# A change to a kernel

A Trainium2 kernel in Tile. Each change is traced through the code before it is run; then its result is given, and at the end why.

## The inputs

From the reference program:

~~~python
D_MODEL = 1024
BATCH = 1
SEQ = 1024
DEPTH = 1
DEC_BATCH = 1
DEC_SEQ = 32
PAST_LEN = 512
CHUNK = 64
Q_BLOCK = 128
PLE_DIM = 256
EPS = 1e-6
A_HEADS = D_MODEL // 128
A_DIM = 64
A_VDIM = 2 * A_DIM
R_HEADS = D_MODEL // 128
R_DK = 64
R_DV = 128
ROPE_BASE = 10000.0
D_FF = -(-8 * D_MODEL // (3 * 256)) * 256
IN_WIDTHS = (
    A_HEADS * 2 * A_DIM,
    A_HEADS * 2 * A_DIM,
    A_HEADS * A_VDIM,
    R_HEADS * R_DK,
    R_HEADS * R_DK,
    R_HEADS * R_DV,
    R_HEADS * R_DV,
    D_MODEL,
    D_MODEL,
)
IN_WIDTH = sum(IN_WIDTHS)
kernel_name = "diffattn_retention_gated_stream_step"
_drawn_inputs = setup_inputs
def setup_inputs(seed: int = 0) -> dict:
    key = jax.random.key(seed)
    ks = jax.random.split(key, 24)
    f32 = jnp.float32
    def nrm(k, shape, s):
        return jax.random.normal(k, shape, f32) * s
    def gain(k, shape):
        return 1.0 + 0.02 * jax.random.normal(k, shape, f32)
    return {
        "x_prompt": nrm(ks[0], (BATCH, SEQ, D_MODEL), 1.0),
        "x_sample": nrm(ks[1], (DEC_BATCH, DEC_SEQ, D_MODEL), 1.0),
        "cache_attn_k": nrm(ks[2], (DEPTH, DEC_BATCH, PAST_LEN, A_HEADS, 2 * A_DIM), 1.0),
        "cache_attn_v": nrm(ks[3], (DEPTH, DEC_BATCH, PAST_LEN, A_HEADS, A_VDIM), 1.0),
        "state_ret": nrm(ks[4], (DEPTH, DEC_BATCH, R_HEADS, R_DK, R_DV), 0.5),
        "p_prompt": nrm(ks[5], (DEPTH, BATCH, SEQ, PLE_DIM), 1.0),
        "p_sample": nrm(ks[6], (DEPTH, DEC_BATCH, DEC_SEQ, PLE_DIM), 1.0),
        "w_in": nrm(ks[7], (DEPTH, D_MODEL, IN_WIDTH), D_MODEL ** -0.5),
        "g_mix_norm": gain(ks[8], (DEPTH, D_MODEL)),
        "g_q_norm": gain(ks[9], (DEPTH, A_DIM)),
        "g_k_norm": gain(ks[10], (DEPTH, A_DIM)),
        "lam_q": nrm(ks[11], (DEPTH, 2, A_DIM), 0.1),
        "lam_k": nrm(ks[12], (DEPTH, 2, A_DIM), 0.1),
        "g_sub_norm": gain(ks[13], (DEPTH, A_VDIM)),
        "g_ret_norm": gain(ks[14], (DEPTH, R_HEADS, R_DV)),
        "w_o": nrm(ks[15], (DEPTH, D_MODEL, D_MODEL), D_MODEL ** -0.5),
        "g_ffn_norm": gain(ks[16], (DEPTH, D_MODEL)),
        "w_ff_gate": nrm(ks[17], (DEPTH, D_MODEL, D_FF), D_MODEL ** -0.5),
        "w_ff_up": nrm(ks[18], (DEPTH, D_MODEL, D_FF), D_MODEL ** -0.5),
        "w_ff_down": nrm(ks[19], (DEPTH, D_FF, D_MODEL), D_FF ** -0.5),
        "g_ple_norm": gain(ks[20], (DEPTH, D_MODEL)),
        "w_ple": nrm(ks[21], (DEPTH, PLE_DIM, D_MODEL), PLE_DIM ** -0.5),
        "w_ple_gate": nrm(ks[22], (DEPTH, D_MODEL, D_MODEL), D_MODEL ** -0.5),
    }
def setup_inputs(seed=0):
    import zlib
    import numpy as np
    out = dict(_drawn_inputs(seed))
    spreads = {}
    factors = {'g_q_norm': 6.523,
     'lam_k': 8.0,
     'g_sub_norm': 6.88,
     'g_ret_norm': 8.0,
     'g_ffn_norm': 4.478,
     'g_ple_norm': 8.0}
    for name, (base, spread) in spreads.items():
        noise = np.random.default_rng([zlib.crc32(name.encode()), seed]).standard_normal(out[name].shape)
        drawn = base * np.exp(spread * noise) if base else spread * noise
        out[name] = __import__('jax').numpy.asarray(drawn.astype(out[name].dtype))
    for name, factor in factors.items():
        out[name] = (out[name] * factor).astype(out[name].dtype)
    return out
~~~

## The kernel

This version passes the check below. Parts that the changes do not touch are left out, as marked.

~~~python
import math
from contextlib import ExitStack
import numpy as np
import concourse.bass as bass
import concourse.bass_isa as bass_isa
import concourse.tile as tile
from concourse import mybir
from concourse._compat import with_exitstack
F32 = mybir.dt.float32
F16 = mybir.dt.float16
BF16 = mybir.dt.bfloat16
I32 = mybir.dt.int32
AF = mybir.ActivationFunctionType
ALU = mybir.AluOpType
AX = mybir.AxisListType
PSUM = bass.MemoryType.PSUM
ABSMAX = bass_isa.ReduceOp.absmax
P = 128
D = 1024
KD = D // P
T = 1056
TP = 1024
TS = 32
NT = 9
H = 8
FF = 2816
NF = FF // P
PAST = 512
CH = 352
NCH = 3
NW = 4
WIDTH = (352, 352, 176, 176)
START = (0, 352, 704, 880)
NS = 13
EPS = 1e-6
LAM_INIT = 0.8 - 0.6 * math.exp(-0.3 * 0)
NEG = -3.0e38
LAG = 4
NQ = 6
FAR = 4
MARGIN = 0.3
def _f(x):
    return float(x)
LAT = 0.13
def V(n, f=1.0, x=0.0):
    return {"V": 0.07 + x + f * n / 960.0}
def S(n, x=0.0):
    return {"S": 0.1 + x + n / 1200.0}
def G(n, x=0.0):
    return {"G": 0.15 + x + 0.0021 * n}
def M(us):
    return {"M": us}
def DM(mb):
    return {"D": mb * 2.9}
def either(*ds):
    out = {}
    for d in ds:
        out.update(d)
    return out
class Flow:
    def __init__(self, buffers):
        self.free = {e: 0.0 for e in "MVSGD"}
        self.buffers = {k: [0.0] * n for k, n in buffers.items()}
        self.waiting = {k: [] for k in buffers}
        self.events, self.sleepers = {}, {}
        self.ready, self.n, self.now = [], 0, 0.0
    def add(self, gen, prio=0, at=None):
        self.n += 1
        self._step([gen, prio, self.n, self.now if at is None else at, None, False], None)
    def _step(self, c, value):
        while True:
# ... lines 72 to 86 left out
            if kind == "get":
                pool = self.buffers[key]
                if not pool:
                    self.waiting[key].append(c)
                    return
                t = min(pool)
                pool.remove(t)
                c[3] = max(c[3], t + LAT)
# ... lines 95 to 112 left out
            elif kind == "prio":
                c[1] = key
            elif kind == "delay":
                c[3] += key
            elif kind == "wait":
# ... lines 118 to 121 left out
    def run(self):
        while self.ready:
            best = None
            for c in self.ready:
                for e, us in c[4].items():
                    start = max(c[3], self.free[e])
                    k = (start + 0.0 if len(c[4]) == 1 else start + 0.3 * us, c[1], c[2])
                    if best is None or k < best[0]:
                        best = (k, c, e, start, us)
            _, c, e, start, us = best
            self.ready.remove(c)
            self.free[e] = start + us
            c[3] = start + us + (0.0 if e == "M" else LAT)
            self._step(c, e)
        assert not self.sleepers and not any(self.waiting.values())
def iter_later(key, us):
    yield ("delay", us)
    yield ("put", key)
def drain(gen):
    spec = next(gen, None)
    while spec is not None:
        try:
            spec = gen.send(next(iter(spec)) if isinstance(spec, dict) else None)
        except StopIteration:
            return
# ... lines 147 to 173 left out
):
    nc = tc.nc
    DT = tc.tile_pool
# ... lines 177 to 179 left out
    pw_d = dram.tile([KD, P, T], F32, name="pw_d")
    x1_d = dram.tile([KD, P, T], F32, name="x1_d")
    mix_d = dram.tile([H, P, 2, T], F16, name="mix_d")
    a_d = dram.tile([NF - NS, P, 2, T], F16, name="a_d")
    def sm(n, tag, bufs=2, dt=F32):
        return small.tile([P, n], dt, tag=tag, name=tag, bufs=bufs)
    def p2of(out, src, n, tag, norm=False):
        c = sm(n, tag + "c")
        yield V(n)
        nc.vector.tensor_scalar(out=c, in0=src, scalar1=1e-6 if tag == "gn" else 1e-36 if norm else 1e-18,
                                scalar2=1e36 if norm else 1e18, op0=ALU.max, op1=ALU.min)
        yield V(n)
        if norm:
            nc.vector.tensor_scalar(out=out.bitcast(I32), in0=c.bitcast(I32), scalar1=1, scalar2=0x7F800000,
                                    op0=ALU.logical_shift_right, op1=ALU.bitwise_and)
            return
        nc.vector.tensor_scalar(out=out.bitcast(I32), in0=c.bitcast(I32), scalar1=0x7F800000,
                                scalar2=None, op0=ALU.bitwise_and)
    cst_sb = const.tile([P, 3, P], F32, name="cst_sb")
    id32 = cst_sb[:, 0, :]
    cmask = cst_sb[:, 1, :]
    ones32 = cst_sb[:, 2, :]
    ones16 = ones32.bitcast(BF16).rearrange("p (c t) -> p c t", t=2)[:, :, 1]
    neghalf = const.tile([P, 4], F32, name="neghalf")
    nc.vector.memset(neghalf, -0.5)
    gcol_sb = const.tile([P, 3, KD], F32, name="gcol_sb")
    gS = const.tile([P, 3, KD], F32, name="gS")
    gd = const.tile([P, 3], F32, name="gd")
    mixun = const.tile([P, H], F32, name="mixun")
# ... lines 209 to 211 left out
    def stage():
        return stg.tile([P, 2 * T], F32, tag="st", name="st")
    def wtile():
        return wpool.tile([P, 3 * NF * P], F16, tag="w", name="w")
    def spread_max(amax, n, tag, at_bank=None):
        if at_bank is None:
            yield ("wait", "id")
        key, pool = at_bank or ("o", ps_o)
        yield ("get", key)
        yield M(0.1)
        pt = pool.tile([P, 512], F32, tag=key, name="mt")
        nc.tensor.transpose(out=pt[0:n, 0:P], in_=amax, identity=id32)
        yield V(P)
        mc = sm(1, tag + "mc")
# ... lines 226 to 228 left out
        else:
            yield V(n)
            row = sm(n, tag + "mr")[0:n]
            nc.vector.tensor_scalar(out=row, in0=id32[0:n, 0:n], scalar1=mc[0:n], scalar2=None, op0=ALU.mult)
        yield M(0.1)
        nc.tensor.matmul(out=pt[:, P:P + n], lhsT=ones32[0:n], rhs=row, start=True, stop=True)
        return pt[:, P:P + n]
    def weight_scale(amax, n, gi, tag, pool=True, norm=False, total=False, at_bank=None):
        p2 = sm(n, tag + "p2", 3)
        if total:
            if at_bank is None:
                yield ("wait", "id")
            key, psum = at_bank or ("o", ps_o)
            yield ("get", key)
            yield M(0.06)
            ps = psum.tile([P, 512], F32, tag=key, name="mt")[:, 0:1]
# ... lines 245 to 270 left out
    def weight_scale_now(amax, n, gi, tag):
        g = weight_scale(amax, n, gi, tag)
        try:
            while True:
                next(g)
        except StopIteration as e:
            return e.value
    pending = []
    def step():
        if pending:
            pending.pop(0)()
    def norm_steps(acc, dg, tag, split, late=0, W=CH):
        pending.extend([lambda: None] * late)
        B = W // 4
        box = []
        def first():
            ps = pss.tile([P, 512], F32, tag="ss", name="ss")
# ... lines 288 to 299 left out
        def second():
            ps, d = box
            nc.tensor.matmul(out=ps[:, 0:W], lhsT=ones32[0:B], rhs=d[0:B], start=True, stop=True)
            split(ps[:, 0:W])
        pending.extend((first, second))
    def split_x(g, xhi, xlo, xf, k, rs, gi):
        nc.vector.scalar_tensor_tensor(out=g, in0=xf, scalar=gS[:, gi, k:k + 1], in1=rs, op0=ALU.mult, op1=ALU.mult)
        nc.scalar.copy(xhi, g)
        eng = nc.gpsimd if k % 2 else nc.vector
        eng.tensor_tensor(out=xlo, in0=g, in1=xhi, op=ALU.subtract)
    def square_sum(pool, xf, k0, k1, acc, W=CH):
        for k in range(k0, k1):
            sq = acc if k == 0 else pool.tile([P, W], F32, tag="sq", name="sq")
            nc.scalar.activation(sq, xf(k), AF.Square)
            if k:
                nc.vector.tensor_tensor(out=acc, in0=acc, in1=sq, op=ALU.add)
    ENG = {"V": nc.vector, "S": nc.scalar, "G": nc.gpsimd}
    def copy(e, out, in_):
        (nc.scalar.copy if e == "S" else ENG[e].tensor_copy)(out, in_)
    at = [0]
    def load_block_steps(src, w, b, gi, tag, rowf, out, tail=False, due=None, late=None, hold=None):
        yield ("get", "st")
        st = stage()[:, 0:KD * 256].rearrange("p (k c) -> p k c", k=KD)
# ... lines 323 to 395 left out
    def mm3(ps, wh, wl, ah, al, first, last):
        nc.tensor.matmul(out=ps, lhsT=wh, rhs=ah, start=first, stop=False)
        nc.tensor.matmul(out=ps, lhsT=wh, rhs=al, start=False, stop=False)
        nc.tensor.matmul(out=ps, lhsT=wl, rhs=ah, start=False, stop=last)
    def pair_tile():
        return wtile()[:, 0:KD * 1024].rearrange("p (k a c) -> p k a c", k=KD, a=2), [None, None]
    def load_pair(srcs, gi, tag, rowf=None):
        w, d = pair_tile()
        for b in range(2):
            drain(load_block_steps(srcs[b], w, b, gi, tag, rowf, d, True))
        return w, d
    with ExitStack() as pa:
        xh = xh_pool.tile([P, KD, 2, T], F16, tag="xh", name="xh")
        ca = pa.enter_context(DT(name="ca", bufs=1))
        xs = ca.tile([P, KD, 2 * TS], F16, name="xs")
        id16 = ca.tile([P, P], F16, name="id16")
        mrow = ca.tile([P, P], BF16, name="mrow")
        nc.vector.memset(mrow, 0.0)
        nc.vector.memset(mrow[0:1, 0:64], 1.0)
        mneg = ca.tile([P, 64], BF16, name="mneg")
        nc.vector.memset(mneg, 0.0)
        nc.vector.memset(mneg[0:1], NEG)
        dec_sb = ca.tile([P, H, 2], F32, name="dec_sb")
        gqk = ca.tile([P, 2, P], F32, name="gqk")
        qkp2 = ca.tile([P, 2], F32, name="qkp2")
        scs = ca.tile([P, 1], F32, name="scs")
        kun = ca.tile([P, 1], F32, name="kun")
        kbound = ca.tile([P, 1], F32, name="kbound")
        lam = ca.tile([P, 1], F32, name="lam")
        nlam = ca.tile([P, 1], F32, name="nlam")
        lsc = ca.tile([P, 1], F32, name="lsc")
        lun = ca.tile([P, 1], F32, name="lun")
        gsub = ca.tile([P, P], F32, name="gsub")
        mb_a = ca.tile([P, 1], F32, name="mb_a")
        hp = pa.enter_context(DT(name="hp", bufs=1))
        wk = pa.enter_context(DT(name="wk", bufs=2))
# ... lines 432 to 434 left out
        ps_o = pa.enter_context(DT(name="ps_o", bufs=3, space=PSUM))
        cs_sb = hp.tile([P, NT, 2, 32], F32, name="cs_sb")
        kT = hp.tile([P, 4, T], F16, name="kT")
        vh = hp.tile([P, NT, 2, P], F16, name="vh")
        oa = hp.tile([P, NQ, P], F32, name="oa")
        qk = hp.tile([P, NQ, P], F32, name="qk")
        qz = [hp.tile([P, P], F32, name="qz%d" % j) for j in range(2)]
        for j in range(2):
            nc.gpsimd.memset(qz[j][64:128], 0.0)
        S2 = hp.tile([P, 2, P], F32, name="S2")
        nc.gpsimd.memset(S2[64:128], 0.0)
        s02 = hp.tile([P, 2, P], F32, name="s02")
        suz = hp.tile([P, 4, P], F32, name="suz")
# ... lines 448 to 452 left out
        gsc = ca.tile([P, 3], F32, name="gsc")
# ... lines 454 to 470 left out
        def const_c():
            yield DM(0.2)
            nc.sync.dma_start(out=cst_sb, in_=cst)
            yield ("delay", 2.0)
            yield ("set", "id")
            yield ("wait", ("x", 0))
            yield V(P)
            nc.vector.tensor_copy(id16, id32)
        def const_g():
# ... lines 480 to 483 left out
            for j in range(2):
# ... lines 485 to 487 left out
                pt = ps_o.tile([P, 512], F32, tag="o", name="t")
# ... lines 489 to 493 left out
        def const_b():
# ... lines 495 to 497 left out
            rows_sb = wk.tile([P, 3, P], F32, tag="th", name="th").rearrange("p a c -> p (a c)")
            lam_sb = wk.tile([P, 2, P], F32, tag="z", name="z", bufs=3)
# ... lines 500 to 565 left out
        def norm_x(i):
            R = P if i < NT - 1 else TS
# ... lines 568 to 583 left out
            sq = pp_.tile([P, 1024], F32, tag="p", name="xsq")
# ... lines 585 to 599 left out
            for b in range(2):
                yield ("get", "o")
                yield M(0.45)
                pt = ps_o.tile([P, 512], F32, tag="o", name="t").rearrange("p (b c) -> p b c", b=4)[:, :, 0:R]
                for k in range(4):
                    nc.tensor.transpose(out=pt[:, k], in_=xf[0:R, (4 * b + k) * P:(4 * b + k + 1) * P], identity=id32[0:R, 0:R])
                if b:
                    yield ("put", "xc")
                    xdone.append(i)
                    if len(xdone) == NT:
                        yield ("put", "w")
                ks = slice(4 * b, 4 * b + 4)
                hi, lo = [xh[:, ks, a, i * P:i * P + P] if i < NT - 1 else xs[:, ks, a * TS:(a + 1) * TS] for a in range(2)]
                g = yield either(S(4 * R), V(4 * R))
                copy(g, hi, pt)
                yield V(4 * R)
                nc.vector.tensor_tensor(out=lo, in0=pt, in1=hi, op=ALU.subtract)
                yield ("put", "o")
            yield ("set", ("x", i))
        def project(w, ps, i, s):
# ... lines 620 to 631 left out
            for g in range(4):
                yield M(0.44)
                gs = slice(g * P, g * P + P)
                c0 = g * 2 * TS
                for k in range(KD):
                    last = k == KD - 1
                    for a in (1, 0) if last else (0, 1):
                        nc.tensor.matmul(out=ps[:, c0:c0 + (2 - a) * TS], lhsT=w[:, k, a, gs], rhs=xs[:, k, 0:(2 - a) * TS],
                                         start=(k == 0 and a == 0), stop=(last and a == 0))
        def fold(i, ps):
# ... lines 642 to 645 left out
            su = wk.tile([P, 4, TS], F32, tag="su", name="su", bufs=1)
            psv = ps[:, 0:8 * TS].rearrange("p (g a c) -> p g a c", g=4, a=2)
            nc.scalar.copy(su, psv[:, :, 1])
            yield V(P)
            nc.vector.tensor_tensor(out=suz[:, :, 0:TS], in0=psv[:, :, 0], in1=su, op=ALU.add)
            yield M(0.5)
            for g in range(4):
                nc.tensor.transpose(out=ps[:, g * P:g * P + P], in_=suz[:, g], identity=id32)
            yield ("put", "su")
            return ps, "pj"
        def rms_small(ss, R, n, tag):
            yield G(0, 0.5 + 0.2 * n)
            r = sm(n, tag + "r", 6)
            nc.gpsimd.tensor_scalar(out=ss[0:R], in0=ss[0:R], scalar1=EPS, scalar2=None, op0=ALU.add)
            nc.gpsimd.tensor_tensor(out=r[0:R], in0=ss[0:R], in1=neghalf[0:R, 0:n], op=ALU.pow)
            return r
        def prep_head_a(h, w, e):
# ... lines 663 to 670 left out
            gr = hp.tile([P, P], F32, tag="grn", name="grn", bufs=2)
# ... lines 672 to 679 left out
        def cache_steps(h, dA, e):
# ... lines 681 to 686 left out
            nc.sync.dma_start(out=vc, in_=cv[h])
            yield ("delay", 6.0)
            am = sm(2, "cam")
            due = h * NT + NT - 1
            yield ("get", "p")
            sq = pp_.tile([P, 1024], F32, tag="p", name="csq").bitcast(BF16)
            for m, (n, src) in enumerate(((1024, st[:, 0:1024]), (512, st[:, 1024:1536]))):
                yield ("prio", 2 if due - at[0] > FAR else -2)
                yield S(n, 0.24)
                nc.scalar.activation(sq[:, 0:n], src, AF.Square, accum_out=am[:, m:m + 1])
            yield ("put", "p")
            yield ("get", "o")
            yield M(0.06)
            pt = ps_o.tile([P, 512], F32, tag="o", name="mt")[:, 0:2]
# ... lines 701 to 729 left out
            kcs = hp.tile([P, 4, PAST], F16, tag="kcs", name="kcs")
            vcs = hp.tile([P, 4, 2, P], F16, tag="vcs", name="vcs")
            for m in range(2):
                yield ("prio", 2 if due - at[0] > FAR else -2)
                yield S(512, 0.08)
                nc.scalar.activation(kcs[:, m], kc[:, m], AF.Copy, scale=s[:, 0:1])
                yield V(512, 1.0, 0.06)
                nc.vector.scalar_tensor_tensor(out=kcs[:, 2 + m], in0=kc[:, m], scalar=s[:, 0:1], in1=kcs[:, m],
                                               op0=ALU.mult, op1=ALU.subtract)
            yield S(512, 0.08)
            nc.scalar.activation(vcs[:, :, 0], vc, AF.Copy, scale=s[:, 1:2])
            yield V(512, 1.0, 0.06)
            nc.vector.scalar_tensor_tensor(out=vcs[:, :, 1], in0=vc, scalar=s[:, 1:2], in1=vcs[:, :, 0],
                                           op0=ALU.mult, op1=ALU.subtract)
            e.update(kcs=kcs, vcs=vcs, sc=sc, kre=kre, do_s=do_s, vsc=vsc)
            yield ("put", "st")
            yield ("set", ("cache", h))
        def attend(key, i, R, q4, sblocks, masked, vblocks, NK, sc_ap, do_ap):
            pm, Z = [], sm(2, "Z", 6)
            nm = sm(2, "nm", 6)
            nb = sm(2, "nb", 6)
            for ms in ((0, 1),) if NK <= 512 else ((0,), (1,)):
                yield ("get", "sc")
                yield M(len(ms) * (2 * NK / 2400.0 + 0.03))
                ps = ps_s.tile([P, 1024], F32, tag="sc", name="sc")
                for m in ms:
# ... lines 756 to 761 left out
                if m:
                    yield ("put", "q4")
                    yield ("set", ("s",) + key)
                yield V(NK * len(ms))
                mc = slice(ms[0], m + 1)
                pv = ps[0:R, 0:512 * len(ms)].rearrange("p (m c) -> p m c", m=len(ms))[:, :, 0:NK] if NK <= 512 else ps[0:R, 0:NK]
                nc.vector.tensor_reduce(out=nm[0:R, mc], in_=pv, axis=AX.X, op=ALU.max, negate=True)
                g = yield either(V(1, 1.0, 0.06), G(1, 0.2))
                ENG[g].tensor_scalar(out=nb[0:R, mc], in0=nm[0:R, mc], scalar1=sc_ap[0:R], scalar2=None, op0=ALU.mult)
                for m in ms:
                    yield ("get", "p")
                    yield S(NK, 0.14)
                    pt = pp_.tile([P, 1024], F32, tag="p", name="p")
                    if NK % P and not m:
                        nc.gpsimd.memset(pt[:, NK:NK + P - NK % P], 0.0)
                    p0 = 512 * ms.index(m)
                    nc.scalar.activation(pt[0:R, 0:NK], ps[0:R, p0:p0 + NK], AF.Exp, bias=nb[0:R, m:m + 1], scale=sc_ap[0:R],
                                         accum_out=Z[0:R, m:m + 1])
                    pm.append(pt)
                yield ("put", "sc")
            yield V(2)
            rz = sm(2, "rz", 6)
            nc.vector.reciprocal(rz[0:R], Z[0:R])
            yield V(1, 1.0, 0.06)
            cz = sm(1, "cz", 6)
            nc.vector.scalar_tensor_tensor(out=cz[0:R], in0=rz[0:R, 1:2], scalar=nlam[0:R], in1=Z[0:R, 0:1],
                                           op0=ALU.mult, op1=ALU.mult)
            p0, p1 = pm[0][0:R, 0:NK], pm[1][0:R, 0:NK]
            yield V(NK, 1.0, 0.06)
            nc.vector.scalar_tensor_tensor(out=p0, in0=p1, scalar=cz[0:R], in1=p0, op0=ALU.mult, op1=ALU.add)
            yield ("put", "p")
            yield V(1)
            dz = sm(1, "dz", 6)
            nc.vector.tensor_tensor(out=dz[0:R], in0=rz[0:R, 0:1], in1=do_ap[0:R], op=ALU.mult)
            nb_ = len(vblocks)
            yield ("get", "aT")
            aT = wk.tile([P, 2, 8, P], F16, tag="aT", name="aT")
            for j0 in range(0, nb_, 4):
                js = range(j0, min(j0 + 4, nb_))
                yield ("get", "o")
                yield M(0.107 * len(js))
                pt = ps_o.tile([P, 512], F32, tag="o", name="t").rearrange("p (b c) -> p b c", b=4)
                for j in js:
                    n = vblocks[j][0]
                    nc.tensor.transpose(out=pt[0:n, j - j0, 0:R], in_=pm[0][0:R, j * P:j * P + n], identity=id32[0:R, 0:R])
                if js[-1] == nb_ - 1:
                    yield ("put", "p")
                n, nj = vblocks[js[-1]][0], len(js)
                hi = aT[0:n, 0, j0:j0 + nj, 0:R]
                g = yield either(S(nj * R, 0.05), V(nj * R, 1.0, 0.06))
                if g == "S":
                    nc.scalar.activation(hi, pt[0:n, 0:nj, 0:R], AF.Copy, scale=lsc[0:n])
                else:
                    nc.vector.tensor_scalar(out=hi, in0=pt[0:n, 0:nj, 0:R], scalar1=lsc[0:n], scalar2=None, op0=ALU.mult)
                yield V(nj * R, 1.0, 0.06)
                nc.vector.scalar_tensor_tensor(out=aT[0:n, 1, j0:j0 + nj, 0:R], in0=pt[0:n, 0:nj, 0:R], scalar=lsc[0:n], in1=hi,
                                               op0=ALU.mult, op1=ALU.subtract)
                yield ("put", "o")
            yield ("get", "o")
            yield M(0.165 * nb_)
            po = ps_o.tile([P, 512], F32, tag="o", name="po")[0:R, 0:P]
            for j in range(nb_):
                n, v_hi, v_lo = vblocks[j]
                nc.tensor.matmul(out=po, lhsT=aT[0:n, 0, j, 0:R], rhs=v_hi, start=(j == 0), stop=False)
                nc.tensor.matmul(out=po, lhsT=aT[0:n, 0, j, 0:R], rhs=v_lo, start=False, stop=False)
            for j in range(nb_):
                n, v_hi, v_lo = vblocks[j]
                nc.tensor.matmul(out=po, lhsT=aT[0:n, 1, j, 0:R], rhs=v_hi, start=False, stop=(j == nb_ - 1))
            yield ("put", "aT")
            yield ("set", ("av",) + key)
            u = key[0] * NT + i
# ... lines 833 to 836 left out
            of = wk.tile([P, P], F32, tag="of", name="of")
            nc.scalar.activation(of[0:R], po, AF.Copy, scale=dz[0:R])
            yield ("put", "o")
            yield S(P, 0.0)
            sq = wk.tile([P, P], F32, tag="sqj", name="sqj", bufs=1)
            ss = sm(1, "oss", 6)
            nc.scalar.activation(sq[0:R], of[0:R], AF.Square, scale=_f(P ** -0.5), accum_out=ss[0:R])
            r = yield from rms_small(ss, R, 1, "oa")
            yield V(P, 1.0, 0.06)
# ... lines 846 to 848 left out
        def rotary(h, i, R, zr):
# ... lines 850 to 853 left out
            ta = wk.tile([P, 2, 2, 32], F32, tag="ta", name="ta")
# ... lines 855 to 857 left out
            tb = wk.tile([P, 2, 2, 32], F32, tag="tb", name="tb")
            sinb = cs_sb[0:R, i, 1].unsqueeze(1).unsqueeze(1).broadcast_to([R, 2, 2, 32])
            nc.gpsimd.tensor_tensor(out=tb[0:R], in0=zrv[0:R], in1=sinb, op=ALU.mult)
            yield G(64)
            nc.gpsimd.tensor_tensor(out=qkv[0:R, :, 0], in0=ta[0:R, :, 0], in1=tb[0:R, :, 1], op=ALU.subtract)
            yield G(64)
            nc.gpsimd.tensor_tensor(out=qkv[0:R, :, 1], in0=ta[0:R, :, 1], in1=tb[0:R, :, 0], op=ALU.add)
        def values(h, i, R, ps, kv, zr, dA, e, buf, key):
            yield ("prio", -1)
            t0 = i * P
            yield S(P, 0.05)
            nc.scalar.activation(kv[0:R, 1], ps[0:R, 256:384], AF.Copy, scale=dA[1][0:R])
            if h and i < NT - 1:
                yield ("wait", ("av", h - 1, NT - 2))
            vs_ = _f(2.0 ** -20) if i < NT - 1 else e["vsc"][0:R]
            yield S(P)
            nc.scalar.activation(vh[0:R, i, 0], ps[0:R, 256:384], AF.Copy, scale=vs_)
            for b in range(2):
                yield S(64, 0.05)
                nc.scalar.activation(zr[0:R, 64 - 64 * b:128 - 64 * b], ps[0:R, 384 + 64 * b:448 + 64 * b], AF.Copy,
                                     scale=e["ddec"][0:R, b:b + 1])
            yield V(P)
            nc.vector.scalar_tensor_tensor(out=vh[0:R, i, 1], in0=ps[0:R, 256:384], scalar=vs_, in1=vh[0:R, i, 0],
                                           op0=ALU.mult, op1=ALU.subtract)
            yield ("put", buf)
            yield ("prio", 1)
# ... lines 884 to 887 left out
        def unit_a(h, i, ps, dA, e):
            R, RT = P, P if i < NT - 1 else TS
# ... lines 890 to 897 left out
            z = wk.tile([P, 2, P], F32, tag="z", name="z", bufs=3)
            nc.scalar.activation(z[0:R], ps[0:R, 0:256], AF.Copy, scale=dA[0][0:R])
            yield ("get", "kv")
            kv = wk.tile([P, 2, P], F32, tag="kv", name="kv", bufs=3)
# ... lines 902 to 904 left out
            zr = wk.tile([P, P], F32, tag="zr", name="zr")
# ... lines 906 to 910 left out
            sq = wk.tile([P, 4, 64], F32, tag="sqz", name="sqz")
            nc.scalar.activation(sq[0:R], zg[0:R], AF.Square, scale=0.125)
            yield V(256)
            ss = sm(4, "qss", 6)
            nc.vector.tensor_reduce(out=ss[0:R], in_=sq[0:R], axis=AX.X, op=ALU.add)
            yield ("put", "sqz")
            r = yield from rms_small(ss, R, 4, "qk")
            g = yield either(G(256), V(256))
            ENG[g].tensor_tensor(out=zg[0:R], in0=zg[0:R], in1=r[0:R].unsqueeze(2).broadcast_to([R, 4, 64]), op=ALU.mult)
            g = yield either(G(256), V(256))
            ENG[g].tensor_tensor(out=z[0:R], in0=z[0:R], in1=gqk[0:R], op=ALU.mult)
            yield ("wait", ("v", h, i))
            yield G(128)
            nc.gpsimd.tensor_tensor(out=kv[0:R, 0], in0=z[0:R, 1], in1=kun[0:R].broadcast_to([R, P]), op=ALU.mult)
            nc.sync.dma_start(out=kvo[h, t0:t0 + RT], in_=kv[0:RT])
            yield ("later", ("kv", 3.0))
            if i == NT - 1:
# ... lines 928 to 931 left out
            st = wk.tile([P, 6, 2, 64], F16, tag="qst", name="qst")
# ... lines 933 to 936 left out
            yield V(384, 1.0, 0.07)
            nc.vector.tensor_tensor(out=sf[:, 1:3], in0=zqk[:, 0], in1=sf[:, 0:4:3], op=ALU.subtract)
            nc.vector.tensor_tensor(out=st[0:R, 4:6], in0=zqk[:, 1].unsqueeze(2).broadcast_to([R, 2, 2, 64]),
                                    in1=st[0:R, 2:4], op=ALU.subtract)
            yield ("put", "z")
            yield ("get", "o")
            yield M(0.336)
            pt = ps_o.tile([P, 1024], F16, tag="o", name="t")
            ptv = pt[:, 0:768].rearrange("p (g c) -> p g c", g=6)
            for g in range(6):
                nc.tensor.transpose(out=ptv[:, g, 0:R], in_=st[0:R, g].rearrange("p a c -> p (a c)"), identity=id16[0:R, 0:R])
            yield ("put", "qst")
            if h and i < NT - 1:
                yield ("wait", ("s", h - 1, NT - 2))
            g = yield either(V(512, 0.5), S(512, -0.09))
            copy(g, kT[:, :, t0:t0 + RT], ptv[:, 2:6, 0:RT])
            yield ("get", "q4")
            g = yield either(V(256, 0.5), S(256, -0.07))
            q4 = wk.tile([P, 2, P], F16, tag="q4", name="q4")
            copy(g, q4[:, :, 0:R], ptv[:, 0:2, 0:R])
            yield ("put", "o")
            if i < NT - 1:
# ... lines 959 to 961 left out
                NK = t0 + P
                sblocks = [(b0, min(512, NK - b0), kT[:, :, b0:min(b0 + 512, NK)]) for b0 in range(0, NK, 512)]
                yield from attend((h, i), i, R, q4, sblocks, True, [(P, vh[:, j, 0], vh[:, j, 1]) for j in range(i + 1)],
                                  NK, scs, e["do_p"])
            else:
                sblocks = [(0, PAST, e["kcs"]), (PAST, TS, kT[:, :, t0:t0 + TS])]
                vblocks = [(P, e["vcs"][:, j, 0], e["vcs"][:, j, 1]) for j in range(4)]
                vblocks.append((P, vh[:, i, 0], vh[:, i, 1]))
                yield from attend((h, i), i, R, q4, sblocks, False, vblocks, PAST + TS, e["sc"], e["do_s"])
            yield ("put", "A")
            yield ("set", ("oa", h, i))
# ... lines 973 to 1006 left out
        def retention(h, i, R, vr, e, box):
# ... lines 1008 to 1010 left out
            pr = ps_o.tile([P, 512], F32, tag="o", name="pr")
# ... lines 1012 to 1016 left out
            qT = wk.tile([P, P], F32, tag="qT", name="qT")
# ... lines 1018 to 1023 left out
            por = ps_o.tile([P, 512], F32, tag="o", name="por")[0:R, 0:P]
# ... lines 1025 to 1029 left out
            inn = wk.tile([P, P], F32, tag="inn", name="inn")
# ... lines 1031 to 1050 left out
        def unit_b(h, i, ps, dB, e):
            R, RT = P, P if i < NT - 1 else TS
# ... lines 1053 to 1059 left out
            vr = wk.tile([P, P], F32, tag="vr", name="vr")
# ... lines 1061 to 1063 left out
            th = wk.tile([P, 3, P], F32, tag="th", name="th")
# ... lines 1065 to 1069 left out
            gu = wk.tile([P, P], F32, tag="gu", name="gu")
# ... lines 1071 to 1079 left out
            sq = wk.tile([P, P], F32, tag="sqj", name="sqj", bufs=1)
# ... lines 1081 to 1084 left out
            of = wk.tile([P, P], F32, tag="orf", name="orf", bufs=3)
# ... lines 1086 to 1093 left out
            mx = wk.tile([P, P], F32, tag="mx", name="mx", bufs=3)
# ... lines 1095 to 1102 left out
            pt = ps_o.tile([P, 512], F32, tag="o", name="t")
# ... lines 1104 to 1107 left out
            mt = hp.tile([P, 2, P], F16, tag="mixT", name="mixT", bufs=4)
# ... lines 1109 to 1118 left out
            def steps(b0, b1):
                if b0 == 0:
                    yield ("get", "w")
                    res.extend(pair_tile())
                    yield ("set", ("wt", ab, h))
                yield ("wait", ("wt", ab, h))
                for b in range(b0, b1):
                    yield from load_block_steps(win[h, 2 * ab + b], res[0], b, 0, "wAB"[1 + ab], None, res[1],
                                                due=h * NT + ab * (LAG if h else 9))
                    yield ("set", ("w", ab, h, b))
# ... lines 1129 to 1134 left out
        def load_wo_0():
            yield ("get", "w")
            yield ("wait", "mixun")
            w, d = pair_tile()
            tail["wos"][0] = w, d
            for j in range(2):
                yield from load_block_steps(wo[j], w, j, None, "o", mixun, d)
            yield ("set", "wo0")
# ... lines 1143 to 1145 left out
            def late():
                if j == 0:
                    yield ("get", "w")
                    tail["wos"][1] = pair_tile()
                    yield ("set", "wo1")
                yield ("wait", "wo1")
                tail["wos"][1][1][j] = d[j]
                return tail["wos"][1][0]
# ... lines 1154 to 1191 left out
        def ple(part):
            yield ("wait", "ple")
            pp16, wp16, pd = tail["ple"]
            for m in (2 * part,):
                for pair in (((m, 0), (m, 1)), ((m + 1, 0), (m + 1, 1)), ((m, 2), (m + 1, 2))):
                    for n, (j, c) in enumerate(pair):
                        yield ("get", "pj")
                        yield M(0.89)
                        pp = ps_j.tile([P, 512], F32, tag="pj", name="pj")[:, 0:CH]
# ... lines 1201 to 1206 left out
                        if n == 0:
                            pws = pp_.tile([P, 1024], F32, tag="p", name="pws")[:, 0:2 * CH].rearrange("p (a t) -> p a t", a=2)
# ... lines 1209 to 1219 left out
        def last_mix():
            for i in range(NT):
                yield ("wait", ("b", H - 1, i))
            nc.sync.dma_start(out=tail["mixs"][:, H - 1], in_=mix_d[H - 1])
        def stream():
# ... lines 1225 to 1233 left out
            for s in range(NT * H + LAG):
                at[0] = s
                h, i = divmod(s, NT)
                if h < H:
# ... lines 1238 to 1265 left out
                    ps = ps_j.tile([P, 512], F32, tag="pj", name="pj")
# ... lines 1267 to 1271 left out
                if s >= LAG:
# ... lines 1273 to 1278 left out
                    ps = ps_j.tile([P, 512], F32, tag="pj", name="pj")
                    yield from project(wBs[h][0], ps, i, s)
                    if (h, i) == (H - 1, NT - 1):
                        tail["mixs"] = xh_pool.tile([P, KD, 2, T], F16, tag="xh", name="mixs")
# ... lines 1283 to 1299 left out
    def bank():
        return psb.tile([P, 512], F32, tag="ps", name="ps")[:, 0:CH]
    rf = const.tile([P, NF], F32, name="rf")
    HK = KD // 2
    A1, A2, A4, S1, S2, S3, S4 = range(7)
    T2, T3, T4 = range(3)
    with ExitStack() as pc:
        ap = pc.enter_context(DT(name="ap0", bufs=1))
        rows_a = [ap.tile([P, 2, T], F16, name="a%d" % j) for j in range(2)]
        def a_row(j):
            return rows_a[j if j < NS else j - NS]
        back, halves = [], {}
        def down_mm(ps, wt, js, c, first=True, last=True):
            cs = slice(c * CH, (c + 1) * CH)
            for j in js:
                a = back[j] if j < NF - NS else a_row(j)
                nc.tensor.matmul(out=ps, lhsT=wt[:, 0, j], rhs=a[:, 0, cs], start=(first and j == js[0]), stop=False)
                nc.tensor.matmul(out=ps, lhsT=wt[:, 1, j], rhs=a[:, 0, cs], start=False, stop=False)
                nc.tensor.matmul(out=ps, lhsT=wt[:, 2, j], rhs=a[:, 1, cs], start=False, stop=(last and j == js[-1]))
                if j == 5:
                    step()
        with ExitStack() as pw:
            tp = pw.enter_context(DT(name="tp", bufs=1, side="right"))
            tT = [tp.tile([P, 3, HK, 2, WIDTH[2 * p]], F16, name="tT%d" % p) for p in range(2)]
# ... lines 1324 to 1329 left out
            def span(c):
                return slice(START[c], START[c] + WIDTH[c])
            def bank_w(c):
                return psb.tile([P, 512], F32, tag="ps", name="ps")[:, 0:WIDTH[c]]
            def either_tt(n, out, in0, in1, op):
                g = yield either(V(n), G(n))
                ENG[g].tensor_tensor(out=out, in0=in0, in1=in1, op=op)
            ROWS = (1, 2)
            def parts16(key, out, src):
                p, name, k = key
                n, CW = ROWS[p], WIDTH[2 * p]
                yield S(n * CW, 0.05)
                nc.scalar.copy(out[0], src)
                yield from either_tt(n * CW, out[1], src, out[0], ALU.subtract)
                for j in range(n):
                    yield ("set", ("o", p, name, k + j))
            def sums(c, k):
                p, CW = c // 2, WIDTH[c]
                n = ROWS[p]
                W = n * CW
# ... lines 1350 to 1353 left out
                def row(ks):
                    return xh1[:, ks, 0, cs], xh1[:, ks, 1, cs]
                def tr(i):
                    return t[:, i, lo, 0], t[:, i, lo, 1]
# ... lines 1358 to 1379 left out
            def residual(c):
                p, odd = divmod(c, 2)
                CW = WIDTH[c]
                cs = span(c)
                xf = xc.tile([P, KD, CW], F32, tag="xf%d" % p, name="xf", bufs=2)
# ... lines 1385 to 1388 left out
                acc = wkb.tile([P, CH], F32, tag="acc", name="acc")[:, 0:n * CW]
                for m in range(KD):
# ... lines 1391 to 1401 left out
                    sq = wkb.tile([P, CH], F32, tag="sq", name="sq")[:, 0:n * CW] if m >= n else acc
# ... lines 1403 to 1410 left out
                B = CW // 4
                ps = pss.tile([P, 512], F32, tag="ss", name="ss")
# ... lines 1413 to 1423 left out
                dg = wkb.tile([P, CH], F32, tag="dg", name="dg")[:, 0:CW]
# ... lines 1425 to 1443 left out
                yield ("put", "ss")
            def split(j, w, s, i, src):
                yield S(HK * P, 0.18)
                nc.scalar.activation(w[:, i, 0], src, AF.Copy, scale=s)
                yield ("delay", 0.4)
                yield V(HK * P, 1.0, 0.06)
                nc.vector.scalar_tensor_tensor(out=w[:, i, 1], in0=src, scalar=s, in1=w[:, i, 0], op0=ALU.mult, op1=ALU.subtract)
                yield ("set", ("gw", j, i))
            def comb_w(out, in0, in1, op):
                yield G(HK * P, 0.1)
                nc.gpsimd.tensor_tensor(out=out, in0=in0, in1=in1, op=op)
                yield ("delay", 0.6)
# ... lines 1456 to 1537 left out
            def gu_out(key, j, cs, pg, pu):
# ... lines 1539 to 1541 left out
                th = tp.tile([P, CH], F32, tag="th", name="th", bufs=2)[:, 0:CW]
# ... lines 1543 to 1555 left out
            def gu_sums(j, p):
                ca, cb = span(2 * p), span(2 * p + 1)
                CW = WIDTH[2 * p]
                def sn(tag):
                    return tp.tile([P, CH], F32, tag=tag, name=tag, bufs=2)[:, 0:CW]
                def product(n):
                    yield ("wait", ("pp", j, p, n))
                    yield ("delay", 0.25)
                    return banks[j, p, n]
                def comb(out, in0, ps, op=ALU.add):
                    yield V(CW, 1.0, 0.06)
                    nc.vector.tensor_tensor(out=out, in0=in0, in1=ps, op=op)
# ... lines 1568 to 1624 left out
            def stream_bc():
# ... lines 1626 to 1649 left out
                for j, p in [(0, 0), (1, 0), (0, 1), (1, 1)] + [(j, p) for j in range(2, NF) for p in range(2)]:
# ... lines 1651 to 1655 left out
                    if (j, p) == (2, 0):
                        pb.close()
                        ap = pc.enter_context(DT(name="ap1", bufs=1))
                        rows_a.extend(ap.tile([P, 2, T], F16, name="a%d" % n) for n in range(2, NS))
# ... lines 1660 to 1682 left out
        wk = pc.enter_context(DT(name="wkC", bufs=2))
        back.extend(ap.tile([P, 2, T], F16, name="b%d" % j) for j in range(NF - NS))
        x2 = xh_pool.tile([P, KD, T], F32, tag="xh", name="x2")
# ... lines 1686 to 1689 left out
        def down_out(ps, d, m, c):
            cs = slice(c * CH, (c + 1) * CH)
            nc.vector.scalar_tensor_tensor(out=x2[:, m, cs], in0=ps, scalar=d, in1=x2[:, m, cs], op0=ALU.mult, op1=ALU.add)
# ... lines 1693 to 1712 left out
        def norm2_sum(pool, c):
            acc = pool.tile([P, CH], F32, tag="acc", name="acc", bufs=1)
            square_sum(pool, lambda k: x2[:, k, c * CH:(c + 1) * CH], 0, KD, acc)
            return acc
        def norm2(pool, acc, xt, c):
            def split(rs):
                for k in range(KD):
                    split_x(pool.tile([P, CH], F32, tag="sq", name="sx"), xt[k // 4][:, k % 4, 0], xt[k // 4][:, k % 4, 1],
                            x2[:, k, c * CH:(c + 1) * CH], k, rs, 2)
            norm_steps(acc, lambda: pool.tile([P, CH], F32, tag="sq", name="dg"), "ne", split)
        def parts(t):
            return t.rearrange("p (k a c) -> p k a c", k=4, a=2)
# ... lines 1725 to 1749 left out
    with ExitStack() as pe:
        wb = pe.enter_context(DT(name="wbE", bufs=1))
        wk = pe.enter_context(DT(name="wkE", bufs=2))
        xts = [xt0] + [[parts(wb.tile([P, 8 * CH], F16, name="xh2_%d%d" % (c, j))) for j in range(2)] for c in (1, 2)]
        for c in range(NCH):
            cs = slice(c * CH, (c + 1) * CH)
            pws = wk.tile([P, KD, CH], F32, tag="pws", name="pws")
# ... lines 1757 to 1759 left out
            for m in range(KD):
# ... lines 1761 to 1765 left out
                for j in range(n):
# ... lines 1767 to 1773 left out
                    th = wk.tile([P, CH], F32, tag="th", name="th")[:, js]
                    nc.scalar.activation(th, ps, AF.Tanh, scale=hdp[:, m // 2:m // 2 + 1])
                    nc.vector.scalar_tensor_tensor(out=th, in0=th, scalar=1.0, in1=pws[:, m, js], op0=ALU.add, op1=ALU.mult)
                    yo = wk.tile([P, CH], F32, tag="yo", name="yo", bufs=3)[:, js]
# ... lines 1778 to 1809 left out
    def col(b, h, n):
        return w[:, :, b + n * h:b + n * h + n]
# ... lines 1812 to 1817 left out
    def cols(m, n):
        k = m.shape[0] // P
        return m.reshape(k, P, m.shape[1] // n, n).transpose(2, 1, 0, 3)
# ... lines 1821 to 1840 left out
_OUTS = [("yT", (KD, P, T)), ("kvo", (H, T, 2, P)), ("ro", (2, H, 64, P))]
def _assemble(yT, kvo, ro):
    y = yT.reshape(D, T).T
    kv = kvo.transpose(2, 1, 0, 3)
    c = np.ascontiguousarray
    return (c(y[:TP])[None], c(y[TP:])[None],
            c(kv[0, :TP])[None, None], c(kv[1, :TP])[None, None], c(ro[0])[None, None],
            c(kv[0, TP:])[None, None], c(kv[1, TP:])[None, None], c(ro[1])[None, None])
def kernel(**inputs):
# ... lines 1850 to 1855 left out
    for name, a in _layout(inputs).items():
        arrays[f"in_{name}_dram"] = a
        args.append(nc.dram_tensor(f"in_{name}_dram", a.shape, _mybir.dt.from_np(a.dtype), kind="ExternalInput").ap())
    for i, (_, shape) in enumerate(_OUTS):
        args.append(nc.dram_tensor(f"out_{i}_dram", shape, _mybir.dt.float32, kind="ExternalOutput").ap())
# ... lines 1861 to 1865 left out
~~~

## The check

Each version is built for the chip and then run in the instruction-level simulator with its race detector on. The run must end, and the outputs must be finite and agree with the reference within bounds. A version can fail by a data race, a semaphore race, a deadlock, NaN or inf, wrong values, a read of memory that it has not written, or a refusal by the build. The simulator fills memory that was never written with NaN and refuses most reads of bytes that still belong to an earlier tile. Tile gives a tile its slot at its first write; tiles of one tag take their slots in the order in which the code first writes them, while other ready work may be reordered; a deadlock over slots is found when the kernel is built.

## Change 1, to the kernel above

~~~diff
--- before.py
+++ after.py
@@ -52,6 +52,12 @@
     return {"M": us}
 def DM(mb):
     return {"D": mb * 2.9}
+def X(us):
+    return {"D": us}
+def xbar(tiles):
+    return 0.5 + 0.027 * tiles
+def landed(tiles):
+    return ("delay", 2.0 + 0.03 * tiles)
 def either(*ds):
     out = {}
     for d in ds:
@@ -789,34 +795,27 @@
             p0, p1 = pm[0][0:R, 0:NK], pm[1][0:R, 0:NK]
             yield V(NK, 1.0, 0.06)
             nc.vector.scalar_tensor_tensor(out=p0, in0=p1, scalar=cz[0:R], in1=p0, op0=ALU.mult, op1=ALU.add)
-            yield ("put", "p")
             yield V(1)
             dz = sm(1, "dz", 6)
             nc.vector.tensor_tensor(out=dz[0:R], in0=rz[0:R, 0:1], in1=do_ap[0:R], op=ALU.mult)
             nb_ = len(vblocks)
+            NB = nb_ * P
+            pf = pm[1].bitcast(F16)
+            hi, lo, src = pf[0:R, 0:NB], pf[0:R, NB:2 * NB], pm[0][0:R, 0:NB]
+            g = yield either(S(NB, 0.05), V(NB, 1.0, 0.06))
+            if g == "S":
+                nc.scalar.activation(hi, src, AF.Copy, scale=lsc[0:R])
+            else:
+                nc.vector.tensor_scalar(out=hi, in0=src, scalar1=lsc[0:R], scalar2=None, op0=ALU.mult)
+            yield V(NB, 1.0, 0.06)
+            nc.vector.scalar_tensor_tensor(out=lo, in0=src, scalar=lsc[0:R], in1=hi, op0=ALU.mult, op1=ALU.subtract)
+            yield ("put", "p")
             yield ("get", "aT")
-            aT = wk.tile([P, 2, 8, P], F16, tag="aT", name="aT")
-            for j0 in range(0, nb_, 4):
-                js = range(j0, min(j0 + 4, nb_))
-                yield ("get", "o")
-                yield M(0.107 * len(js))
-                pt = ps_o.tile([P, 512], F32, tag="o", name="t").rearrange("p (b c) -> p b c", b=4)
-                for j in js:
-                    n = vblocks[j][0]
-                    nc.tensor.transpose(out=pt[0:n, j - j0, 0:R], in_=pm[0][0:R, j * P:j * P + n], identity=id32[0:R, 0:R])
-                if js[-1] == nb_ - 1:
-                    yield ("put", "p")
-                n, nj = vblocks[js[-1]][0], len(js)
-                hi = aT[0:n, 0, j0:j0 + nj, 0:R]
-                g = yield either(S(nj * R, 0.05), V(nj * R, 1.0, 0.06))
-                if g == "S":
-                    nc.scalar.activation(hi, pt[0:n, 0:nj, 0:R], AF.Copy, scale=lsc[0:n])
-                else:
-                    nc.vector.tensor_scalar(out=hi, in0=pt[0:n, 0:nj, 0:R], scalar1=lsc[0:n], scalar2=None, op0=ALU.mult)
-                yield V(nj * R, 1.0, 0.06)
-                nc.vector.scalar_tensor_tensor(out=aT[0:n, 1, j0:j0 + nj, 0:R], in0=pt[0:n, 0:nj, 0:R], scalar=lsc[0:n], in1=hi,
-                                               op0=ALU.mult, op1=ALU.subtract)
-                yield ("put", "o")
+            aT = wk.tile([P, 2 * 8 * P], F16, tag="aT", name="aT")[:, 0:2 * NB].rearrange("p (a j c) -> p a j c", a=2, c=P)
+            yield X(xbar(2 * nb_ * R // 16))
+            nc.sync.dma_start_transpose(out=aT.rearrange("p a j c -> p (a j) c")[:, :, 0:R], in_=pf[0:R, 0:2 * NB])
+            yield landed(2 * nb_ * R // 16)
+            yield ("put", "p")
             yield ("get", "o")
             yield M(0.165 * nb_)
             po = ps_o.tile([P, 512], F32, tag="o", name="po")[0:R, 0:P]
~~~

### Trace

1. The diff, hunk by hunk.
 - Helpers `X`, `xbar` and `landed` are added. They yield cost dicts on Flow engine "D" and a `("delay", ...)` tuple.
 - In `attend`, the first `("put", "p")` after the mix moves below the new split.
 - New: `pf = pm[1].bitcast(F16)`, with `hi`, `lo` in `pm[1]` and `src` in `pm[0]`. Tag "p", tile [P,1024] F32.
 - The per-block fp32 TensorE transposes through tag "o" are removed, with their two evacuations per group.
 - `aT` becomes [P, 2048] F16, sliced to 2*NB and viewed as (a j c). One `nc.sync.dma_start_transpose` writes it.
 - The second `("put", "p")` follows `landed`.

2. Helpers. `free` in `Flow` is made from "MVSGD", so engine "D" exists. The printed `run` reads `c[4].items()`, which suits `{"D": us}`. The kind "delay" is handled by `c[3] += key`. These steer the order in which code is emitted; they do not synchronise the chip. No name in the module that is printed collides with `X`, `xbar` or `landed`.

3. Sizes. `unit_a` has `R, RT = P, P if i < NT - 1 else TS`, which binds as R = 128 always, so `attend` sees R = 128 in the decode unit too.
 - i = 0: nb_ = 1, NB = 128, NK = 128. hi is halves 0:128, lo 128:256.
 - i = 3: nb_ = 4, NB = 512. hi is 0:512, lo 512:1024.
 - i = 7: nb_ = 8, NB = 1024, lo ends at 2048. `pm[1]` has 1024 words, that is 2048 halves: an exact fit.
 - i = 8: five vblocks, NB = 640, NK = 544. lo ends at 1280.
 `aT` has 2*8*128 = 2048 halves, the same bytes per partition as [2,8,128] before, so no space changes.

4. Does `src` read unwritten columns when NB exceeds NK? Only i = 8 has 640 > 544. 544 % 128 = 32, so `nc.gpsimd.memset(pt[:, NK:NK + P - NK % P], 0.0)` fills 544:640 for `not m`, which is `pm[0]`. The mix writes only 0:544 of `pm[0]`. All 640 columns of `src` are thus written. The same columns of `pm[1]` are not zeroed, but hi and lo together rewrite halves 0:1280, which is everything the DMA reads. The memset line closes it.

5. Does hi overwrite weights of the second map that are still needed? The last read of `p1` is `in0=p1` in the scalar_tensor_tensor that forms `p0`. hi then writes the same tile on ScalarE or VectorE. The access is to one tile under a bitcast view, so the write-after-read is a dependency that Tile tracks, and it emits the semaphore. hi and lo read `pm[0]` and `pm[1]` and write `pm[1]` at disjoint halves: hi [0,NB), lo [NB,2NB). There is no partial overlap of an operand with its output, so a two-port mode has nothing to disturb.

6. Neighbours on VectorE: the lo instruction reads `hi`, written by either engine just before. If both run on VectorE, the Trainium skill says that the pipeline drain alone does not make a same-engine read-after-write safe (VectorE: DVE Perf Modes). Tile records this edge, because both operands are slices of the tracked tile. Both SBUF inputs start at partition 0, so the quadrant rule is met. Outputs are fp16 in SBUF, not PSUM.

7. Is the scale right on the other axis? Before, `lsc[0:n]` was applied on key partitions; now `lsc[0:R]` on query partitions. `lsc` is one [P, 1] tile, and its writer is in left-out lines. It was applied to partition c of every block j alike, so a per-key meaning was impossible; one value on all partitions is what fits. The range read, 128 partitions, is the same as before with n = 128. The read moves earlier by a few Flow yields only; `nlam` and `do_ap` are read earlier still. Whether a left-out wait separates them cannot be seen.

8. Values. Before: fp32 transpose, then hi = fp16(x*lsc), lo = fp16(x*lsc - hi). Now: the same two operations, then a move of 2-byte data. The arithmetic is elementwise, so the products in `po` are the same numbers. The three matmul terms are unchanged.

9. Transposed layout. Input column a*NB + j*128 + c of row r should land at partition c, block (a j), column r. The view `"p (a j c) -> p a j c"` with a=2, c=128 gives j = nb_, and merging (a j) gives 2*nb_ blocks of 128. For i = 3: lo block 2 is column 512 + 256 = 768, block 6, and the matmul reads `aT[0:n, 1, 2]`, which is 4 + 2 = 6. For i = 8: lo block 4 is 640 + 512 = 1152, block 9 = 5 + 4. Both agree, provided the builder cuts the input into 128-column blocks; its code for a three-dimensional output is not printed.

10. Legality of the DMA. The Trainium skill (DMA: Bandwidth & Descriptors) asks for HWDGE, an SBUF destination, a 2-byte dtype, a partition count that is a multiple of 16 and 32-byte alignment. Here: `nc.sync`, SBUF to SBUF, F16, 128 partitions. Block starts are multiples of 256 bytes. Source offset 0 of the tile; slots are padded. All conditions hold.

11. Can two transposes corrupt each other? That needs two descriptor streams. All printed transposing DMAs are this one line on `nc.sync`, one stream, and Tile would serialise a second. Remote writes do not occur in the printed code.

12. Slots. Tag "p": `pm[0]` is last touched by the lo instruction, then one put; `pm[1]` is last touched by the DMA, then one put. Two gets and two puts, as before. No "p" is requested between. While waiting for "aT", one "p" is held, as before. Releases of `aT` still come after the last `po` matmul. The "o" gets and puts of the removed loop were paired, so tag "o" loses whole cycles. First writes of `aT` stay in code order, now by the DMA; its inputs precede it in the code, so the sync queue meets no cycle.

13. Does `po` start before the data lands? The `landed` delay is only an estimate, but the matmuls read `aT`, the destination of the DMA, so Tile waits for the full completion count. The next user of `pm[1]`'s slot waits likewise through the release, which depends on all accessors.

14. Leftovers: `n`, `v_hi`, `v_lo` are rebound in the matmul loops. `js`, `nj` and the loop's `pt` are not used in printed lines afterwards; lines 833-836 are left out.

15. Forecast: no fault follows from the printed lines. The riskiest new access is the DMA's read of `pm[1]` and write of `aT`, closed by Tile's tracking of both tiles and by the `"p a j c -> p (a j) c"` view that matches the matmul indices. The remaining doubt is the builder's handling of a blocked SBUF-to-SBUF transpose. The version is expected to pass.

Verdict before the run: it passes the check (chance of passing: 77 in 100).

### Result

The version passed the check. It also gave the right result on a Trainium2 chip.

## Why change 1 passed

A near version read memory that it had not written, or went out of bounds:

~~~text
RuntimeError: Attempt to read data for sbuf tensor aT_2217 (id: 444) accessed memory that's potentially conflicting with
  - aT_1989 (line 815, id: 400)
~~~

From that version to this one:

~~~diff
--- before.py
+++ after.py
@@ -812,9 +812,8 @@
             yield ("put", "p")
             yield ("get", "aT")
-            RT = P if i < NT - 1 else TS
             aT = wk.tile([P, 2 * 8 * P], F16, tag="aT", name="aT")[:, 0:2 * NB].rearrange("p (a j c) -> p a j c", a=2, c=P)
-            yield X(xbar(2 * nb_ * RT // 16))
-            nc.sync.dma_start_transpose(out=aT.rearrange("p a j c -> p (a j) c")[:, :, 0:RT], in_=pf[0:RT, 0:2 * NB])
-            yield landed(2 * nb_ * RT // 16)
+            yield X(xbar(2 * nb_ * R // 16))
+            nc.sync.dma_start_transpose(out=aT.rearrange("p a j c -> p (a j) c")[:, :, 0:R], in_=pf[0:R, 0:2 * NB])
+            yield landed(2 * nb_ * R // 16)
             yield ("put", "p")
             yield ("get", "o")
~~~

The place easiest to break is the decode unit, i = 8. `R, RT = P, P if i < NT - 1 else TS` gives R = 128 there, and `attend` receives R. The `po` matmuls read `aT[0:n, 0, j, 0:R]` and `aT[0:n, 1, j, 0:R]`, 128 columns in each of 5 hi and 5 lo blocks. The deciding rule, from the check's statement, is that every column these matmuls read must first be written in that tile.

The passing line meets it: `[:, :, 0:R], in_=pf[0:R, 0:2 * NB]` writes all 128 columns of 10 blocks. Its source is full too: `hi` and `lo` cover rows 0:R and halves 0:1280, and the memset fills columns 544:640 of `pm[0]`.

The near version set `RT = P if i < NT - 1 else TS` and moved `0:RT`, so at i = 8 it wrote columns 0:32 and left 32:128 of each block as an earlier `aT` had them. The message names a read of `aT_2217` in conflict with `aT_1989`, an earlier tile of the same tag. The reader is likely the first `po` matmul of a decode unit; the message does not name the instruction. For i below 8, RT = R, and the two versions agree.

The trace in hindsight. Step 3 decided it: "`attend` sees R = 128 in the decode unit too". Recounted: 2*NB is 256 halves at i = 0, 1024 at i = 3, 2048 at i = 7 and 1280 at i = 8; blocks 6 and 9 of step 9 are right.

One closure is missing. Steps 9 and 13 check block order and arrival, but no step sets the DMA's written columns 0:R against the matmul's 0:R, which is what the near version broke.

Step 9 rested on a guess about the builder's 128-column blocks; the result settles it, on the chip too. Step 7 on the writer of `lsc`, step 11 on other transposing DMAs and step 14 on `js`, `nj` and `pt` rested on left-out lines.

To carry over. When a DMA transpose replaces PE transposes and evacuations, compare, for the short last unit, the columns that the DMA writes with those that the matmul reads, using the value of `R` actually passed and not the count of valid rows.
